# A change to a kernel

A Trainium2 kernel in Tile. Each change is traced through the code before it is run; then its result is given, and at the end why.

## The inputs

From the reference program:

~~~python
D_MODEL = 1024
BATCH = 1
SEQ = 256
DEPTH = 2
N_A_LAYERS = DEPTH // 2
N_B_LAYERS = DEPTH - N_A_LAYERS
LRU_WIDTH = D_MODEL
LRU_HEADS = 8
LRU_BLOCK = LRU_WIDTH // LRU_HEADS
CONV_WIDTH = 4
LRU_C = 8.0
ATTN_HEADS = 16
ATTN_HEAD_DIM = 64
ATTN_WIDTH = ATTN_HEADS * ATTN_HEAD_DIM
Q_BLOCK = 128
PEER_HEADS = 8
PEER_NKEYS = 128
PEER_EXPERTS = PEER_NKEYS * PEER_NKEYS
PEER_TOPK = 16
PEER_QDIM = 256
PEER_HALF = PEER_QDIM // 2
PEER_CHUNK = 128
PLE_DIM = 256
EPS = 1e-6
kernel_name = 'yoco_rglru_stickbreak_peer'
_drawn_inputs = setup_inputs
def setup_inputs(seed: int = 0) -> dict:
    key = jax.random.key(seed)
    ks = jax.random.split(key, 28)
    nrm = jax.random.normal
    f32 = jnp.float32
    a8 = jax.random.uniform(ks[9], (N_A_LAYERS, LRU_WIDTH), f32, 0.9, 0.999)
    a0 = a8 ** (1.0 / LRU_C)
    return {
        'x': nrm(ks[0], (BATCH, SEQ, D_MODEL), f32),
        'p': nrm(ks[1], (DEPTH, BATCH, SEQ, PLE_DIM), f32),
        'norm_mix': 1.0 + 0.02 * nrm(ks[2], (DEPTH, D_MODEL), f32),
        'a_w_in': nrm(ks[3], (N_A_LAYERS, D_MODEL, 2 * LRU_WIDTH), f32) * D_MODEL ** -0.5,
        'a_conv_w': nrm(ks[4], (N_A_LAYERS, CONV_WIDTH, LRU_WIDTH), f32) * CONV_WIDTH ** -0.5,
        'a_conv_b': 0.02 * nrm(ks[5], (N_A_LAYERS, LRU_WIDTH), f32),
        'a_w_r': nrm(ks[6], (N_A_LAYERS, LRU_HEADS, LRU_BLOCK, LRU_BLOCK), f32) * LRU_BLOCK ** -0.5,
        'a_w_i': nrm(ks[7], (N_A_LAYERS, LRU_HEADS, LRU_BLOCK, LRU_BLOCK), f32) * LRU_BLOCK ** -0.5,
        'a_b_r': 0.02 * nrm(ks[8], (N_A_LAYERS, LRU_WIDTH), f32),
        'a_b_i': 0.02 * nrm(ks[10], (N_A_LAYERS, LRU_WIDTH), f32),
        'a_lambda': jnp.log(a0) - jnp.log1p(-a0),
        'a_w_out': nrm(ks[11], (N_A_LAYERS, LRU_WIDTH, D_MODEL), f32) * LRU_WIDTH ** -0.5,
        'kv_norm': 1.0 + 0.02 * nrm(ks[12], (D_MODEL,), f32),
        'w_kv': nrm(ks[13], (D_MODEL, 2 * ATTN_WIDTH), f32) * D_MODEL ** -0.5,
        'b_w_q': nrm(ks[14], (N_B_LAYERS, D_MODEL, ATTN_WIDTH), f32) * D_MODEL ** -0.5,
        'b_w_o': nrm(ks[15], (N_B_LAYERS, ATTN_WIDTH, D_MODEL), f32) * ATTN_WIDTH ** -0.5,
        'norm_ffn': 1.0 + 0.02 * nrm(ks[16], (DEPTH, D_MODEL), f32),
        'peer_w_q': nrm(ks[17], (DEPTH, D_MODEL, PEER_HEADS * PEER_QDIM), f32) * D_MODEL ** -0.5,
        'peer_sub_keys': nrm(ks[18], (DEPTH, PEER_HEADS, 2, PEER_NKEYS, PEER_HALF), f32) * PEER_HALF ** -0.5,
        'peer_u': nrm(ks[19], (DEPTH, PEER_EXPERTS, D_MODEL), f32) * D_MODEL ** -0.5,
        'peer_v': nrm(ks[20], (DEPTH, PEER_EXPERTS, D_MODEL), f32) * (PEER_HEADS * PEER_TOPK) ** -0.5,
        'norm_ple': 1.0 + 0.02 * nrm(ks[21], (DEPTH, D_MODEL), f32),
        'ple_w_gate': nrm(ks[22], (DEPTH, D_MODEL, D_MODEL), f32) * D_MODEL ** -0.5,
        'ple_w_proj': nrm(ks[23], (DEPTH, PLE_DIM, D_MODEL), f32) * PLE_DIM ** -0.5,
        'final_norm': 1.0 + 0.02 * nrm(ks[24], (D_MODEL,), f32),
    }
def setup_inputs(seed=0):
    import zlib
    import numpy as np
    out = dict(_drawn_inputs(seed))
    spreads = {}
    factors = {'norm_mix': 5.044,
     'a_b_r': 8.0,
     'a_b_i': 8.0,
     'kv_norm': 5.493,
     'norm_ffn': 29.029,
     'norm_ple': 200.0,
     'final_norm': 23.282}
    for name, (base, spread) in spreads.items():
        noise = np.random.default_rng([zlib.crc32(name.encode()), seed]).standard_normal(out[name].shape)
        drawn = base * np.exp(spread * noise) if base else spread * noise
        out[name] = __import__('jax').numpy.asarray(drawn.astype(out[name].dtype))
    for name, factor in factors.items():
        out[name] = (out[name] * factor).astype(out[name].dtype)
    return out
~~~

## The kernel

This version passes the check below. Parts that the changes do not touch are left out, as marked.

~~~python
from contextlib import ExitStack
import concourse.bass as bass
import concourse.tile as tile
from concourse import mybir
from concourse._compat import with_exitstack
from concourse.masks import make_identity
F32 = mybir.dt.float32
F32R = mybir.dt.float32r
BF16 = mybir.dt.bfloat16
I32 = mybir.dt.int32
U32 = mybir.dt.uint32
AF = mybir.ActivationFunctionType
ALU = mybir.AluOpType
AX = mybir.AxisListType
PSUM = bass.MemoryType.PSUM
DRAM = bass.MemoryType.DRAM
P = 128
D = 1024
C = D // P
T = 256
DEPTH = 2
NK = 128
K = 16
HEADS = 8
TS = 128
QT = 4
NQ = (T - TS) // QT
PIECES = 16
EPS = 1e-6
LOWEST = -3.0e38
MASKED = -1.0e30
VECS = ["norm_mix0", "norm_mix1", "conv_w0", "conv_w1", "conv_w2", "conv_w3", "conv_b",
        "b_r", "b_i", "lam", "kv_norm", "norm_ffn0", "norm_ffn1", "norm_ple0", "norm_ple1",
        "final_norm"]
class Columns:
    def __init__(self, tiles):
        self.tiles = tiles
    def __getitem__(self, key):
        n = D // len(self.tiles)
        k = key[1].start // n
        return self.tiles[k][:, key[1].start - k * n:key[1].stop - k * n]
class Trunk:
    def __init__(self, ctx, tc, a):
        self.ctx, self.tc, self.nc, self.a = ctx, tc, tc.nc, a
        nc = self.nc
        self.const = ctx.enter_context(tc.tile_pool(name="const", bufs=1))
        self.hid = ctx.enter_context(tc.tile_pool(name="hid", bufs=1))
        self.raws = ctx.enter_context(tc.tile_pool(name="raws", bufs=3))
        self.halves = ctx.enter_context(tc.tile_pool(name="halves", bufs=3))
        self.small = ctx.enter_context(tc.tile_pool(name="small", bufs=1))
        self.dram = ctx.enter_context(tc.tile_pool(name="dram", bufs=1, space=DRAM))
        self.ps_acc = ctx.enter_context(tc.tile_pool(name="ps_acc", bufs=1, space=PSUM))
        self.ps_lin = ctx.enter_context(tc.tile_pool(name="ps_lin", bufs=2, space=PSUM))
        self.ps_misc = ctx.enter_context(tc.tile_pool(name="ps_misc", bufs=2, space=PSUM))
# ... lines 55 to 57 left out
        self.vec = c.tile([P, len(VECS), C], F32, name="vec")
        self.h = self.row_of(self.hid, "h")
        nc.sync.dma_start(self.vec, a["vecs"])
        self.ready = {}
        self.asked, self.cleared = [0] * DEPTH, [0] * DEPTH
        self.head = ExitStack()
        pool = self.head.enter_context(tc.tile_pool(name="head", bufs=1, side="right", reuse_waits="tile"))
        raw = [pool.tile([P, D // 2], F32, name=f"raw{k}") for k in range(2)]
# ... lines 66 to 74 left out
        self.mean = c.tile([P, 1], F32, name="mean")
        nc.vector.memset(self.mean, 1.0 / D)
        self.eps = c.tile([P, 1], F32, name="eps")
        nc.vector.memset(self.eps, EPS)
        self.least = c.tile([P, 1], F32, name="least")
        nc.vector.memset(self.least, 1.3e-35)
        self.ident = c.tile([P, P], F32, name="ident")
        make_identity(nc, self.ident)
        self.iota = c.tile([P, K], BF16, name="iota")
        nc.gpsimd.iota(self.iota, pattern=[[1, K]], base=0, channel_multiplier=0,
                       allow_small_or_imprecise_dtypes=True)
        self.pos = c.tile([P, 2], F32, name="pos")
        nc.gpsimd.iota(self.pos, pattern=[[P, 2]], base=0, channel_multiplier=1,
                       allow_small_or_imprecise_dtypes=True)
        self.ints = c.tile([P, NK], F32, name="ints")
        nc.gpsimd.iota(self.ints, pattern=[[1, NK]], base=0, channel_multiplier=0,
                       allow_small_or_imprecise_dtypes=True)
        self.zero = c.tile([P, 128], F32, name="zero")
        nc.vector.memset(self.zero, 0.0)
        self.G = [self.dram.tile([NK * NK * TS, 1], F32, name=f"G{l}") for l in range(DEPTH)]
    def row_of(self, pool, name):
        return [pool.tile([P, T], F32, name=f"{name}{i}") for i in range(C)]
    def uid(self, s):
        self.n += 1
        return f"{s}_{self.n}"
    def v(self, name, c):
        return self.vec[:, VECS.index(name), c:c + 1]
    def split(self, raw, hi, lo):
        self.copied = self.nc.scalar.copy(out=hi, in_=raw)
        self.lows.append(self.nc.vector.tensor_tensor(out=lo, in0=raw, in1=hi.bitcast(F32), op=ALU.subtract))
        return hi, lo
    def pair(self, pool, shape, tag, bufs=None):
        return [pool.tile(shape, F32R, tag=tag + k, name=self.uid(tag + k), bufs=bufs) for k in "HL"]
    def temp(self):
        return self.small.tile([P, T], F32, tag="temp", name=self.uid("temp"), bufs=2)
    def load(self, dst, src):
        with self.tc.issue_after(self.fetched.ins):
            self.nc.sync.dma_start(dst, src)
    def ahead(self, name, i, pool=None):
        self.ready[name, i] = self.fetch(name, i, pool)
    def fetch(self, name, i, pool=None):
        if (name, i) in self.ready:
            return self.ready.pop((name, i))
        raw = self.raws.tile([P, D], F32, tag="raw", name=self.uid("raw"))
        self.fetched = self.nc.sync.dma_start(raw, self.a[name][i])
        return self.split(raw, *self.pair(pool or self.halves, [P, D], "w"))
    def mm3(self, out, sH, sL, mH, mL, start, stop):
        mm = self.nc.tensor.matmul
        mm(out, lhsT=sH, rhs=mH, start=start, stop=False, skip_group_check=True)
        mm(out, lhsT=sH, rhs=mL, start=False, stop=False, skip_group_check=True)
        mm(out, lhsT=sL, rhs=mH, start=False, stop=stop, skip_group_check=True)
    def lin(self, name, i, xs, ps=None):
        wH, wL = self.fetch(name, i)
        if ps is None:
            ps = self.ps_lin.tile([P, T], F32, tag="lin", name=self.uid("lin"))
        for c in range(C):
            s = slice(c * P, (c + 1) * P)
            self.mm3(ps, wH[:, s], wL[:, s], xs[c][0], xs[c][1], c == 0, c == C - 1)
        return ps
    def lins(self, name, tiles, xs, ps=None, abreast=None):
        ps = ps or (lambda k: self.ps_lin.tile([P, T], F32, tag="lin", name=self.uid("lin")))
        n = abreast or 2
        first = [(self.fetch(name, i), ps(k)) for k, i in enumerate(tiles[:n])]
        for cs in ([c] for c in range(C)) if abreast else (range(C - 1), (C - 1,)):
            for (wH, wL), out in first:
                for c in cs:
                    s = slice(c * P, (c + 1) * P)
                    self.mm3(out, wH[:, s], wL[:, s], xs[c][0], xs[c][1], c == 0, c == C - 1)
        for _, out in first:
            yield out
        for k, i in enumerate(tiles[n:]):
            yield self.lin(name, i, xs, ps(k + n))
    def gain(self, pool, c, g, tag):
        hi, lo = self.pair(pool, [P, T], f"{tag}{c}")
        self.nc.scalar.activation(hi, self.h[c], AF.Copy, scale=self.v(g, c))
        self.lows.append(self.nc.vector.scalar_tensor_tensor(
            out=lo, in0=self.h[c], scalar=self.v(g, c), in1=hi.bitcast(F32), op0=ALU.mult, op1=ALU.subtract))
        return hi, lo
    def tally(self, pool, c, adder, tables=None):
        nc = self.nc
        if c == 0:
            self.tot = pool.tile([P, T], F32, tag="tot", name=self.uid("tot"))
        sq = pool.tile([P, T], F32, tag="sq", name=self.uid("sq"), bufs=2) if c else self.tot
        if c == C - 1:
            with self.tc.issue_after(tables.ins):
                tables = nc.scalar.preload_act_table_set("sqrt_and_others")
            with self.tc.issue_after(tables.ins):
                nc.scalar.activation(sq, self.h[c], AF.Square)
            adder = nc.vector
        else:
            nc.scalar.activation(sq, self.h[c], AF.Square)
        if c:
            adder.tensor_tensor(out=self.tot, in0=self.tot, in1=sq, op=ALU.add)
        if c < C - 1:
            return
        ps = self.ps_misc.tile([P, 512], F32, tag="misc", name=self.uid("ss"))
        for t in range(2):
            nc.tensor.matmul(ps[:, T + t:T + t + 1], lhsT=self.tot[:, t * P:(t + 1) * P], rhs=self.mean,
                             start=True, stop=True)
        r = self.small.tile([P, 2], F32, tag="r", name=self.uid("r"))
        self.sqrt = nc.scalar.activation(r, ps[:, T:T + 2], AF.Sqrt, bias=self.eps)
        nc.vector.reciprocal(r, r)
        for t in range(2):
            nc.tensor.matmul(ps[:, t * P:(t + 1) * P], lhsT=r[:, t:t + 1].to_broadcast([P, P]), rhs=self.ident,
                             start=True, stop=True)
        self.rstd = ps[:, :T], r
    def rstd_sb(self, pool):
        ps, r = self.rstd
        row = pool.tile([P, T], F32, tag="row", name=self.uid("row"))
        self.nc.scalar.copy(out=row, in_=ps)
        return row, r
    def add_h(self, c, ps):
        self.nc.vector.tensor_tensor(out=self.h[c], in0=self.h[c], in1=ps, op=ALU.add)
    def clear_some(self, l):
        self.asked[l] += 1
        if self.asked[l] % 3 and self.cleared[l] < PIECES:
            self.clear(l, self.cleared[l])
            self.cleared[l] += 1
    def clear(self, l, k):
        g = self.G[l].rearrange("(p k r f) one -> k p r (f one)", k=PIECES, p=NK, f=128)
        self.load(g[k], self.zero.unsqueeze(1).to_broadcast([P, NK * TS // PIECES // 128, 128]))
    def rglru(self):
        nc, a, tc = self.nc, self.a, self.tc
        V = nc.vector
        with ExitStack() as ph:
            pool = ph.enter_context(tc.tile_pool(name="lru", bufs=1, reuse_waits="tile"))
            gates = [pool.tile([P, 2, 2, P], F32, name=f"gates{i}") for i in range(C // 2)]
            G = nc.gpsimd
            lam = self.vec[:, VECS.index("lam"), :]
            tiny = lambda s: pool.tile([P, C], F32, name=self.uid(s))
            e, d, s, s2, acc, m = (tiny(k) for k in ("e", "d", "s", "s2", "acc", "m"))
# ... lines 206 to 209 left out
            for c in range(C):
                xs.append(self.gain(pool, c, "norm_mix0", "x"))
                self.tally(pool, c, V, last)
            row, _ = self.rstd_sb(pool)
            G.tensor_scalar(out=d, in0=e, scalar1=2.0, scalar2=None, op0=ALU.add)
            V.reciprocal(d, d)
            G.tensor_tensor(out=s, in0=e, in1=d, op=ALU.mult)
            G.tensor_tensor(out=s2, in0=s, in1=s, op=ALU.mult)
            G.tensor_scalar(out=acc, in0=s2, scalar1=1.0 / 21, scalar2=1.0 / 19, op0=ALU.mult, op1=ALU.add)
            for k in range(17, 0, -2):
                G.tensor_tensor(out=acc, in0=acc, in1=s2, op=ALU.mult)
                G.tensor_scalar(out=acc, in0=acc, scalar1=1.0 / k, scalar2=None, op0=ALU.add)
            G.tensor_tensor(out=acc, in0=acc, in1=s, op=ALU.mult)
            sp8, nsp8 = tiny("sp8"), tiny("nsp8")
            G.tensor_scalar(out=m, in0=m, scalar1=8.0, scalar2=None, op0=ALU.mult)
            G.tensor_scalar(out=acc, in0=acc, scalar1=16.0, scalar2=None, op0=ALU.mult)
            G.tensor_tensor(out=sp8, in0=acc, in1=m, op=ALU.add)
            G.tensor_scalar(out=nsp8, in0=sp8, scalar1=-1.0, scalar2=None, op0=ALU.mult)
            xc, rg, ig, av = (self.row_of(pool, k) for k in ("xc", "rg", "ig", "av"))
            spare = lambda k: self.ps_acc.tile([P, T], F32, tag=f"acc{k % 4}", name=self.uid("x"))
            lins = self.lins("w_in", range(C, 2 * C), xs, spare)
            for c in range(C):
                ps = next(lins)
                if c % 2 == 0:
                    if c + 1 < C:
                        self.ahead("w_in", C + c + 1)
                    self.load(gates[c // 2], a["w_gates"][c // 2])
                self.clear_some(0)
                o = xc[c]
                xb = pool.tile([P, T], F32, tag="xb", name=self.uid("xb"), bufs=2)
                V.tensor_tensor(out=xb, in0=ps, in1=row, op=ALU.mult)
                nc.scalar.activation(o, xb, AF.Identity, scale=self.v("conv_w3", c), bias=self.v("conv_b", c))
                for j in range(1, 4):
                    V.scalar_tensor_tensor(out=o[:, j:], in0=xb[:, :T - j], scalar=self.v(f"conv_w{3 - j}", c),
                                           in1=o[:, j:], op0=ALU.mult, op1=ALU.add)
                g = self.ps_misc.tile([P, 2, T], F32, tag="misc", name=self.uid("gate"))
                nc.tensor.matmul(g[:, 0], lhsT=gates[c // 2][:, c % 2, 0], rhs=o, start=True, stop=True)
                nc.tensor.matmul(g[:, 1], lhsT=gates[c // 2][:, c % 2, 1], rhs=o, start=True, stop=True)
                nc.scalar.activation(rg[c], g[:, 0], AF.Sigmoid, bias=self.v("b_r", c))
                last = nc.scalar.activation(ig[c], g[:, 1], AF.Sigmoid, bias=self.v("b_i", c))
            y = []
            for c in range(C):
                ps = self.lin("w_in", c, xs, self.ps_acc.tile([P, T], F32, tag=f"acc{c % 4}", name=self.uid("y")))
                self.clear_some(0)
                y.append(pool.tile([P, T], F32, name=f"y{c}"))
                V.tensor_tensor(out=y[c], in0=ps, in1=row, op=ALU.mult)
                r = rg[c]
                with tc.issue_after(last.ins):
                    nc.scalar.activation(av[c], r, AF.Exp, scale=nsp8[:, c:c + 1])
                    tanh = nc.scalar.activation(r, r, AF.Tanh, scale=sp8[:, c:c + 1])
                sq = pool.tile([P, T], F32, tag="asq", name=self.uid("asq"), bufs=2)
                G.tensor_tensor(out=sq, in0=av[c], in1=av[c], op=ALU.mult)
                V.scalar_tensor_tensor(out=r, in0=sq, scalar=1.0, in1=r, op0=ALU.add, op1=ALU.mult)
                G.tensor_tensor(out=ig[c], in0=ig[c], in1=xc[c], op=ALU.mult)
            for i in range(3):
                self.ahead("w_out", i, None if i else pool)
            for c in range(C):
                with tc.issue_after(tanh.ins):
                    sqrt = nc.scalar.activation(rg[c], rg[c], AF.Sqrt, bias=self.least)
            gs = []
            for c in range(-4, C):
                if c >= 0:
                    with tc.issue_after(sqrt.ins):
                        nc.scalar.activation(y[c], y[c], AF.Gelu_apprx_tanh)
                    V.tensor_tensor(out=y[c], in0=xc[c], in1=y[c], op=ALU.mult)
# ... lines 275 to 290 left out
    def attention(self):
        nc, a, V, tc = self.nc, self.a, self.nc.vector, self.tc
        with ExitStack() as ph:
            pool = ph.enter_context(tc.tile_pool(name="att", bufs=1, reuse_waits="tile"))
            work = ph.enter_context(tc.tile_pool(name="attw", bufs=2, reuse_waits="tile"))
            ntri = pool.tile([P, P], F32, name="ntri")
            nones = pool.tile([P, P], F32, name="nones")
            valid = pool.tile([P, P], F32, name="valid")
            hide = pool.tile([P, P], BF16, name="hide")
            identb = pool.tile([P, P], BF16, name="identb")
# ... lines 301 to 309 left out
            vv = pool.tile([P, 2, D], F32, name="vv")
# ... lines 311 to 316 left out
            spare = lambda k: self.ps_acc.tile([P, T], F32, tag=f"acc{k % 4}", name=self.uid("k"))
# ... lines 318 to 321 left out
            acc = [self.ps_acc.tile([P, 512], F32, tag=f"acc{i}", name=self.uid("acc")) for i in range(4)]
# ... lines 323 to 333 left out
            for g in range(C):
                ps = self.lin("w_qa", g, xq)
                self.clear_some(1)
                qT = work.tile([P, T], F32, tag="qT", name=self.uid("qT"))
                V.scalar_tensor_tensor(out=qT, in0=ps, scalar=0.125, in1=row, op0=ALU.mult, op1=ALU.mult)
                oT = self.temp()
                for j in range(2):
                    hs = slice(j * 64, (j + 1) * 64)
                    z = self.ps_misc.tile([P, 384], F32, tag="misc", name=self.uid("z"))
# ... lines 343 to 345 left out
                    sp = work.tile([P, 384], F32, tag="sp", name=self.uid("sp"))
# ... lines 347 to 357 left out
                    A = work.tile([P, 384], F32, tag="A", name=self.uid("A"))
                    exp = nc.scalar.activation(A, z, AF.Exp)
                    o = self.ps_acc.tile([P, 512], F32, tag=f"acc{j}", name=self.uid("o"))
# ... lines 361 to 375 left out
    def route(self, l, hd, pool, xs, r):
        nc, a, V = self.nc, self.a, self.nc.vector
        tl = lambda shape, dt, s, bufs=None: pool.tile(shape, dt, tag=s, name=self.uid(s), bufs=bufs)
        keys = tl([P, 2, NK], F32, "keys")
        self.load(keys, a[f"keys{l}"][:, 2 * hd:2 * hd + 2])
        ps_s = self.ps_acc.tile([P, 2, 2, NK], F32, tag=f"acc{hd % 4}", name=self.uid("ps_s"))
        if hd == 0:
            pss = list(self.lins(f"w_q{l}", range(2), xs))
        else:
            spare = lambda p: self.ps_acc.tile([P, T], F32, tag=f"acc{2 + p}", name=self.uid("q")) if hd == 1 else None
            pss = [self.lin(f"w_q{l}", 2 * hd + p, xs, spare(p)) for p in range(2)]
        for p in range(2):
            qT = self.small.tile([P, T], F32, tag="qT", name=self.uid("qT"), bufs=2)
            nc.scalar.copy(out=qT, in_=pss[p])
            for t in range(2):
                nc.tensor.matmul(ps_s[:, t, p], lhsT=qT[:, t * P:(t + 1) * P], rhs=keys[:, p],
                                 start=True, stop=True)
        S = ps_s
        sv, si = tl([P, 2, 2, K], F32, "sv"), tl([P, 2, 2, K], U32, "si")
        for t in range(2):
            for p in range(2):
                yield
                s, s2 = S[:, t, p], tl([P, NK], F32, "s2")
                V.max(out=sv[:, t, p, :8], in_=s)
                V.match_replace(out=s2, in_to_replace=sv[:, t, p, :8], in_values=s, imm_value=LOWEST)
                V.max(out=sv[:, t, p, 8:], in_=s2)
                V.max_index(out=si[:, t, p, :8], in_max=sv[:, t, p, :8], in_values=s)
                V.max_index(out=si[:, t, p, 8:], in_max=sv[:, t, p, 8:], in_values=s2)
        yield
        sif = tl([P, 2, 2, K], BF16, "sif")
        V.tensor_copy(out=sif, in_=si)
        cand, cand2 = tl([P, 2, 80], F32, "cand"), tl([P, 80], F32, "cand2")
        V.tensor_tensor(out=cand[:, :, :16], in0=sv[:, :, 1, :], in1=sv[:, :, 0, 0:1].to_broadcast([P, 2, 16]),
                        op=ALU.add)
        V.tensor_tensor(out=cand[:, :, 16:72].rearrange("p t (a b) -> p t a b", b=8),
                        in0=sv[:, :, 0, 1:8].unsqueeze(3).to_broadcast([P, 2, 7, 8]),
                        in1=sv[:, :, 1, 0:8].unsqueeze(2).to_broadcast([P, 2, 7, 8]), op=ALU.add)
        V.tensor_tensor(out=cand[:, :, 72:80], in0=sv[:, :, 0, 8:16],
                        in1=sv[:, :, 1, 0:1].to_broadcast([P, 2, 8]), op=ALU.add)
        cv, ci = tl([P, 2, K], F32, "cv"), tl([P, 2 * K], U32, "ci")
        for t in range(2):
# ... lines 417 to 422 left out
            if t == 0:
                yield
        yield
        gt, gs = tl([P, 2, K], F32, "gt"), tl([P, 2, 1], F32, "gs")
        V.tensor_tensor(out=gt, in0=cv, in1=cv[:, :, 0:1].to_broadcast([P, 2, K]), op=ALU.subtract)
        if r is not None:
            V.tensor_tensor(out=gt, in0=gt, in1=r.unsqueeze(2).to_broadcast([P, 2, K]), op=ALU.mult)
        nc.scalar.activation(gt, gt, AF.Exp)
        row, col = tl([P, 2 * K], U32, "row"), tl([P, 2 * K], U32, "col")
        V.tensor_scalar(out=row, in0=ci, scalar1=3, scalar2=None, op0=ALU.logical_shift_right)
        V.tensor_scalar(out=col, in0=ci, scalar1=7, scalar2=None, op0=ALU.bitwise_and)
        ab, tail, b8 = tl([P, 2 * K, 2], BF16, "ab"), tl([P, 2 * K], F32, "tail"), tl([P, 2 * K], F32, "b8")
        V.scalar_tensor_tensor(out=tail, in0=row, scalar=9.0, in1=col, op0=ALU.is_equal, op1=ALU.mult)
        V.tensor_scalar(out=b8, in0=row, scalar1=1.0, scalar2=8.0, op0=ALU.is_equal, op1=ALU.mult)
        V.tensor_scalar(out=ab[:, :, 0], in0=row, scalar1=-1.0, scalar2=0.0, op0=ALU.add, op1=ALU.max)
        V.tensor_tensor(out=ab[:, :, 0], in0=ab[:, :, 0], in1=tail, op=ALU.add)
        V.tensor_tensor(out=ab[:, :, 1], in0=col, in1=tail, op=ALU.subtract)
        V.tensor_tensor(out=ab[:, :, 1], in0=ab[:, :, 1], in1=b8, op=ALU.add)
        yield
        hot = tl([P, 4 * K, K], BF16, "hot")
        V.tensor_tensor(out=hot, in0=self.iota.unsqueeze(1).to_broadcast([P, 4 * K, K]),
                        in1=ab.rearrange("p k x -> p (k x)").unsqueeze(2).to_broadcast([P, 4 * K, K]),
                        op=ALU.is_equal)
        yield
        h4 = hot.rearrange("p (t k x) a -> p t k (x a)", t=2, x=2)
        V.tensor_tensor(out=h4, in0=h4,
                        in1=sif.rearrange("p t x a -> p t (x a)").unsqueeze(2).to_broadcast([P, 2, K, 2 * K]),
                        op=ALU.mult)
        yield
        ks = slice(hd * K, (hd + 1) * K)
        V.tensor_reduce(out=self.picks[:, :, ks].rearrange("p t k x -> p t (k x)"),
                        in_=hot.rearrange("p (t m) a -> p t m a", t=2), axis=AX.X, op=ALU.add)
        first, second = self.picks[:, 0, ks, 0], self.picks[:, 0, ks, 1]
        ef, ei = tl([P, K], F32, "ef"), self.places[:, ks]
        V.scalar_tensor_tensor(out=ef, in0=second, scalar=float(NK), in1=first, op0=ALU.mult, op1=ALU.add)
        V.tensor_scalar(out=ei, in0=ef, scalar1=float(TS), scalar2=self.pos[:, 0:1], op0=ALU.mult, op1=ALU.add)
        V.tensor_reduce(out=gs, in_=gt, axis=AX.X, op=ALU.add)
        V.reciprocal(gs, gs)
        V.tensor_tensor(out=self.shares[:, :, ks], in0=gt, in1=gs.to_broadcast([P, 2, K]), op=ALU.mult)
        assert self.cleared[l] == PIECES
        mates = []
        for k in range(hd * K, (hd + 1) * K):
            i = nc.gpsimd.indirect_dma_start(
                out=self.G[l][:, :], out_offset=bass.IndirectOffsetOnAxis(ap=self.places[:, k:k + 1], axis=0),
                in_=self.shares[:, 0, k:k + 1], in_offset=None, compute_op=ALU.add)
            for q in mates:
                self.tc.declare_no_dep(i.ins, q.ins, reason="a head's experts are distinct")
            mates.append(i)
        yield
    def turn_picks(self, pool):
        nc, V = self.nc, self.nc.vector
        ps = self.ps_acc.tile([P, 3, T - TS], F32, tag="acc3", name=self.uid("turn"))
        for i, src in enumerate((self.picks[:, 1, :, 0], self.picks[:, 1, :, 1], self.shares[:, 1])):
            nc.tensor.matmul(ps[:, i], lhsT=src, rhs=self.ident, start=True, stop=True)
        which = pool.tile([P, 2, T - TS], F32, name=self.uid("which"))
        gate = pool.tile([P, 2, T - TS], F32R, name=self.uid("gate"))
        nc.scalar.copy(out=which, in_=ps[:, :2])
        nc.scalar.copy(out=gate[:, 0], in_=ps[:, 2])
        V.tensor_tensor(out=gate[:, 1], in0=ps[:, 2], in1=gate[:, 0].bitcast(F32), op=ALU.subtract)
        self.which, self.gate = which, gate.bitcast(F32)
    def hots(self, pool, q):
        V = self.nc.vector
        ts = slice(q * QT, (q + 1) * QT)
        second = pool.tile([P, QT, NK], F32R, tag="second", name=self.uid("second"), bufs=2)
        V.tensor_tensor(out=second, in0=self.ints.unsqueeze(1).to_broadcast([P, QT, NK]),
                        in1=self.which[:, 1, ts].unsqueeze(2).to_broadcast([P, QT, NK]), op=ALU.is_equal)
        first = pool.tile([P, QT, 2, NK], F32R, tag="first", name=self.uid("first"), bufs=2)
        for j in range(QT):
            t = q * QT + j
            for x in range(2):
                V.tensor_scalar(out=first[:, j, x], in0=self.ints, scalar1=self.which[:, 0, t:t + 1],
                                scalar2=self.gate[:, x, t:t + 1], op0=ALU.is_equal, op1=ALU.mult)
        return second, first
    def bank_of_gates(self, q, hots, A, e):
        nc, V = self.nc, self.nc.vector
        second, first = hots
        ps = self.ps_acc.tile([P, QT, NK], F32, tag=f"acc{q % 4}", name=self.uid("gates"))
        for j in range(QT):
            for x in range(2):
                nc.tensor.matmul(ps[:, j], lhsT=second[:, j], rhs=first[:, j, x], start=j == 0 and x == 0,
                                 stop=x == 1, skip_group_check=True)
        ps = ps.rearrange("p j e -> p e j")
        ts = slice(TS + q * QT, TS + (q + 1) * QT)
        V.tensor_tensor(out=A[:, :e, ts], in0=A[:, :e, ts], in1=ps[:, :e], op=ALU.mult)
        nc.scalar.copy(out=A[:, e:, ts], in_=ps[:, e:])
    def before_peer(self):
        self.early_pool, self.first_pool = ExitStack(), ExitStack()
        self.early, self.first = (st.enter_context(self.tc.tile_pool(name=n, bufs=1, side="right", reuse_waits="tile"))
                                  for st, n in ((self.early_pool, "early"), (self.first_pool, "first")))
        self.x0 = []
    def peer(self, l):
        nc, a, V, tc = self.nc, self.a, self.nc.vector, self.tc
        NB, TAIL, NX = 4, 2, 2
        self.side = side = ExitStack()
        with ExitStack() as ph:
            ph.enter_context(self.early_pool)
            early = self.early
            with ExitStack() as up:
                pool = up.enter_context(tc.tile_pool(name="up", bufs=1, reuse_waits="tile"))
                self.picks = pool.tile([P, 2, HEADS * K, 2], F32, name=self.uid("picks"))
                self.shares = pool.tile([P, 2, HEADS * K], F32, name=self.uid("shares"))
                self.places = pool.tile([P, HEADS * K], I32, name=self.uid("places"))
                stage = up.enter_context(ExitStack())
                rt = stage.enter_context(tc.tile_pool(name="route", bufs=1, reuse_waits="tile"))
                with self.first_pool:
                    row, r = self.rstd
                    heads = [self.route(l, hd, rt, self.x0, r) for hd in range(NX)]
                    next(heads[0])
                    xs = []
                    for c in range(C):
                        x = self.temp()
                        V.scalar_tensor_tensor(out=x, in0=self.h[c], scalar=self.v(f"norm_ffn{l}", c),
                                               in1=row, op0=ALU.mult, op1=ALU.mult)
                        xs.append(self.split(x, *self.pair(pool, [P, T], f"x{c}")))
                    for hd in heads[1:]:
                        next(hd)
                acts = ph.enter_context(tc.tile_pool(name="acts", bufs=1, side="right", reuse_waits="tile"))
                A = acts.tile([P, NK, T], F32, name=self.uid("act"))
                while self.cleared[l] < PIECES:
                    self.clear_some(l)
                heads += [self.route(l, hd, rt, xs, None) for hd in range(NX, HEADS)]
                pieces = (hd for hd in heads for _ in hd)
                made, done, begun = [], 0, None
                for e in range(NK):
                    if begun is None and e >= 4:
                        for _ in range(2):
                            with tc.issue_after(self.lows[-1].ins):
                                if next(pieces, None) is None:
                                    begun = begun or e
                        if begun:
                            stage.close()
                            rt = stage.enter_context(tc.tile_pool(name="hots", bufs=1, reuse_waits="tile"))
                            with tc.issue_after(self.lows[-1].ins):
                                self.turn_picks(rt)
                    bank = self.ps_misc.tile([P, T], F32, tag="misc", name=self.uid("u")) if e % 4 > 1 else None
                    ps = self.lin(f"u{l}", e, xs, bank)
                    if begun:
                        with tc.issue_after(self.lows[-1].ins):
                            for hots in made:
                                self.bank_of_gates(NQ - 1 - done, hots, A, e)
                                done += 1
                            until = min(NQ, NQ * (e - begun + 1) // (NK - 3 - begun))
                            made = [self.hots(rt, NQ - 1 - q) for q in range(done, until)]
                    split = T - QT * done
                    if done:
                        g = rt.tile([P, T - TS], F32, tag="gelu", name=self.uid("gelu"), bufs=2)[:, :QT * done]
                        nc.scalar.activation(g, ps[:, split:], AF.Gelu_apprx_tanh)
                    gelu = nc.scalar.activation(A[:, e, :split], ps[:, :split], AF.Gelu_apprx_tanh)
                    if done:
                        V.tensor_tensor(out=A[:, e, split:], in0=g, in1=A[:, e, split:], op=ALU.mult)
                assert done == NQ
            acc = [self.ps_acc.tile([P, 2, T], F32, tag=f"acc{i}", name=self.uid("acc")) for i in range(4)]
            proj_pool = side.enter_context(tc.tile_pool(name="proj", bufs=1, reuse_waits="tile"))
            late = ph.enter_context(tc.tile_pool(name="late", bufs=3, reuse_waits="tile"))
            def gates(e):
                pool = late if e else early
                gt = pool.tile([P, NB, TS], F32, tag="gt", name=self.uid("gt"))
                self.load(gt, self.G[l].rearrange("(p e t) one -> p e (t one)", p=NK, t=TS)[:, e:e + NB])
                return gt
            ahead, tail = gates(0), []
            for e in range(NK):
                if e % NB == 0:
                    gt, ahead = ahead, gates(e + NB) if e + NB < NK else None
                gp = early if e < 2 else late
                with tc.issue_after(self.lows[-3].ins):
                    V.tensor_tensor(out=A[:, e, :TS], in0=A[:, e, :TS], in1=gt[:, e % NB], op=ALU.mult)
                wH, wL = self.split(A[:, e], *self.pair(gp, [P, T], "a", 2 if e < 2 else None))
                tail.append((e, self.fetch(f"v{l}", e), (wH, wL)))
                if NK - TAIL <= e < NK - 1:
                    continue
                for b in range(4):
                    for k, (vH, vL), (wH, wL) in tail:
                        for c in (2 * b, 2 * b + 1):
                            s = slice(c * P, (c + 1) * P)
                            self.mm3(acc[b][:, c % 2], vH[:, s], vL[:, s], wH, wL,
                                     k == 0 and c % 2 == 0, k == NK - 1)
                tail = []
        self.nextx = side.enter_context(tc.tile_pool(name="nextx", bufs=1, reuse_waits="tile"))
        self.xk, self.ys = [], []
        with ExitStack() as ph:
            pool = ph.enter_context(tc.tile_pool(name="ple", bufs=1, reuse_waits="tile"))
# ... lines 604 to 607 left out
            for c in range(C):
                self.add_h(c, acc[c // 2][:, c % 2])
                xs.append(self.gain(pool, c, f"norm_ple{l}", "x"))
                self.tally(pool, c, nc.gpsimd, gelu)
            row, _ = self.rstd_sb(pool)
            spare = lambda k: self.ps_acc.tile([P, T], F32, tag=f"acc{k % 4}", name=self.uid("gate"))
            lins = self.lins(f"w_gate{l}", range(C), xs, spare)
            gated = []
            helper = lambda c: V if c >= (C - 3 if l == DEPTH - 1 else C - 1) else nc.gpsimd
            for c in range(C + 1):
                if c < C:
                    g = pool.tile([P, T], F32, tag="gate", name=self.uid("gate"), bufs=3)
                    V.tensor_tensor(out=g, in0=next(lins), in1=row, op=ALU.mult)
                    sig = nc.scalar.activation(g, g, AF.Sigmoid)
                    gated.append(g)
                if c:
                    self.add_h(c - 1, gated[c - 1])
# ... lines 625 to 632 left out
    def after_ple(self, l, c):
        if l == 0:
            self.xk.append(self.gain(self.nextx, c, "kv_norm", "xk"))
        else:
            y = self.nextx.tile([P, T], F32, name=f"y{c}")
            self.nc.vector.tensor_scalar(out=y, in0=self.h[c], scalar1=self.v("final_norm", c), scalar2=None,
                                         op0=ALU.mult)
            self.ys.append(y)
    def proj(self, l, pool):
        nc = self.nc
        raw = self.raws.tile([P, D], F32, tag="raw", name=self.uid("praw"))[:, :2 * T]
# ... lines 644 to 647 left out
        for c in range(C):
            ps = self.ps_lin.tile([P, T], F32, tag="lin", name=self.uid("proj"))
# ... lines 650 to 654 left out
    def finish(self):
        r, _ = self.rstd
        with self.tc.tile_pool(name="fin", bufs=1, reuse_waits="tile") as pool:
            for c in range(0, C, 2):
                y = pool.tile([P, 2, T], F32, name=f"y{c}")
                for k in range(2):
                    self.nc.vector.tensor_tensor(out=y[:, k], in0=self.ys[c + k], in1=r, op=ALU.mult)
                self.nc.sync.dma_start(self.a["out"][:, c:c + 2], y)
        self.side.close()
    def run(self):
        self.rglru()
        self.peer(0)
        self.attention()
        self.peer(1)
        self.finish()
@with_exitstack
def trunk(ctx, tc, a):
    Trunk(ctx, tc, a).run()
# ... lines 673 to 675 left out
    def chunks(v):
        return v.reshape(C, P).T
    def tiles(w):
        k, n = w.shape
        t = w.reshape(k // P, P, n // P, P).transpose(2, 1, 0, 3)
        return np.ascontiguousarray(t).reshape(n // P, P, k)
# ... lines 682 to 705 left out
def kernel(**inputs):
# ... lines 707 to 711 left out
    a = {k: nc.dram_tensor(k, v.shape, mybir.dt.from_np(v.dtype), kind="ExternalInput").ap()
         for k, v in arrays.items()}
    a["out"] = nc.dram_tensor("out", (P, C, T), F32, kind="ExternalOutput").ap()
# ... lines 715 to 720 left out
~~~

## The check

Each version is built for the chip and then run in the instruction-level simulator with its race detector on. The run must end, and the outputs must be finite and agree with the reference within bounds. A version can fail by a data race, a semaphore race, a deadlock, NaN or inf, wrong values, a read of memory that it has not written, or a refusal by the build. The simulator fills memory that was never written with NaN and refuses most reads of bytes that still belong to an earlier tile. Tile gives a tile its slot at its first write; tiles of one tag take their slots in the order in which the code first writes them, while other ready work may be reordered; a deadlock over slots is found when the kernel is built.

## Change 1, to the kernel above

~~~diff
--- before.py
+++ after.py
@@ -22,7 +22,10 @@
 NK = 128
 K = 16
 HEADS = 8
-TS = 128
+NG, NJ = 6, 8
+X = NG * NJ
+TS = P + X
+LATE = 3
 QT = 4
 NQ = (T - TS) // QT
 PIECES = 16
@@ -83,8 +86,11 @@
         self.iota = c.tile([P, K], BF16, name="iota")
         nc.gpsimd.iota(self.iota, pattern=[[1, K]], base=0, channel_multiplier=0,
                        allow_small_or_imprecise_dtypes=True)
-        self.pos = c.tile([P, 2], F32, name="pos")
-        nc.gpsimd.iota(self.pos, pattern=[[P, 2]], base=0, channel_multiplier=1,
+        self.pos = c.tile([P, 1], F32, name="pos")
+        nc.gpsimd.iota(self.pos, pattern=[[P, 1]], base=0, channel_multiplier=1,
+                       allow_small_or_imprecise_dtypes=True)
+        self.more = c.tile([P, X], F32, name="more")
+        nc.gpsimd.iota(self.more, pattern=[[1, X]], base=P, channel_multiplier=0,
                        allow_small_or_imprecise_dtypes=True)
         self.ints = c.tile([P, NK], F32, name="ints")
         nc.gpsimd.iota(self.ints, pattern=[[1, NK]], base=0, channel_multiplier=0,
@@ -92,6 +98,8 @@
         self.zero = c.tile([P, 128], F32, name="zero")
         nc.vector.memset(self.zero, 0.0)
         self.G = [self.dram.tile([NK * NK * TS, 1], F32, name=f"G{l}") for l in range(DEPTH)]
+        self.turned = [[self.dram.tile([P, X], dt, name=f"turned{k}{l}") for k, dt in enumerate((I32, F32))]
+                       for l in range(DEPTH)]
     def row_of(self, pool, name):
         return [pool.tile([P, T], F32, name=f"{name}{i}") for i in range(C)]
     def uid(self, s):
@@ -193,6 +201,7 @@
     def clear(self, l, k):
         g = self.G[l].rearrange("(p k r f) one -> k p r (f one)", k=PIECES, p=NK, f=128)
         self.load(g[k], self.zero.unsqueeze(1).to_broadcast([P, NK * TS // PIECES // 128, 128]))
+        assert NK * TS % (PIECES * 128) == 0
     def rglru(self):
         nc, a, tc = self.nc, self.a, self.tc
         V = nc.vector
@@ -455,40 +464,72 @@
         first, second = self.picks[:, 0, ks, 0], self.picks[:, 0, ks, 1]
         ef, ei = tl([P, K], F32, "ef"), self.places[:, ks]
         V.scalar_tensor_tensor(out=ef, in0=second, scalar=float(NK), in1=first, op0=ALU.mult, op1=ALU.add)
-        V.tensor_scalar(out=ei, in0=ef, scalar1=float(TS), scalar2=self.pos[:, 0:1], op0=ALU.mult, op1=ALU.add)
+        V.tensor_scalar(out=ei, in0=ef, scalar1=float(TS), scalar2=self.pos, op0=ALU.mult, op1=ALU.add)
         V.tensor_reduce(out=gs, in_=gt, axis=AX.X, op=ALU.add)
         V.reciprocal(gs, gs)
         V.tensor_tensor(out=self.shares[:, :, ks], in0=gt, in1=gs.to_broadcast([P, 2, K]), op=ALU.mult)
+        if hd < HEADS - LATE:
+            self.scatter(l, hd)
+        yield
+    def scatter(self, l, hd):
         assert self.cleared[l] == PIECES
         mates = []
         for k in range(hd * K, (hd + 1) * K):
-            i = nc.gpsimd.indirect_dma_start(
+            i = self.nc.gpsimd.indirect_dma_start(
                 out=self.G[l][:, :], out_offset=bass.IndirectOffsetOnAxis(ap=self.places[:, k:k + 1], axis=0),
                 in_=self.shares[:, 0, k:k + 1], in_offset=None, compute_op=ALU.add)
             for q in mates:
                 self.tc.declare_no_dep(i.ins, q.ins, reason="a head's experts are distinct")
+            for q, _ in self.mores:
+                self.tc.declare_no_dep(i.ins, q.ins, reason="other positions")
             mates.append(i)
-        yield
+        self.firsts += mates
+    def scatter_more(self, l, hd):
+        for g in range(NG):
+            i = self.nc.gpsimd.indirect_dma_start(
+                out=self.G[l][:, :], out_offset=bass.IndirectOffsetOnAxis(ap=self.place2[:, hd, g:g + 1], axis=0),
+                in_=self.gate2[:, hd, g:g + 1], in_offset=None, compute_op=ALU.add)
+            for q in self.firsts:
+                self.tc.declare_no_dep(i.ins, q.ins, reason="other positions")
+            for q, round in self.mores:
+                if round != g:
+                    self.tc.declare_no_dep(i.ins, q.ins, reason="other positions")
+            if hd:
+                before = mybir.DependencyInfo(mybir.DependencyClass.Sync, mybir.DependencyReason.DATA)
+                self.tc.add_manual_dep(i.ins, self.mores[-NG][0].ins.name, before, reason="the same positions")
+            self.mores.append((i, g))
+    def turn_more(self, l, pool, turned):
+        V = self.nc.vector
+        place = pool.tile([P, X], I32, name=self.uid("tplace"))
+        ef, gate = self.which[:, 1, :X], self.gate[:, 0, :X]
+        V.scalar_tensor_tensor(out=ef, in0=self.which[:, 1, :X], scalar=float(NK), in1=self.which[:, 0, :X],
+                               op0=ALU.mult, op1=ALU.add)
+        V.scalar_tensor_tensor(out=place, in0=ef, scalar=float(TS), in1=self.more, op0=ALU.mult, op1=ALU.add)
+        V.tensor_copy(out=gate, in_=turned[:, 2, :X])
+        for src, via, dst in ((place, self.turned[l][0], self.place2), (gate, self.turned[l][1], self.gate2)):
+            self.load(via[:, :], src)
+            self.load(dst, via.rearrange("(h k) (j g) -> (k j) h g", h=HEADS, g=NG))
     def turn_picks(self, pool):
         nc, V = self.nc, self.nc.vector
-        ps = self.ps_acc.tile([P, 3, T - TS], F32, tag="acc3", name=self.uid("turn"))
+        ps = self.ps_acc.tile([P, 3, P], F32, tag="acc3", name=self.uid("turn"))
         for i, src in enumerate((self.picks[:, 1, :, 0], self.picks[:, 1, :, 1], self.shares[:, 1])):
             nc.tensor.matmul(ps[:, i], lhsT=src, rhs=self.ident, start=True, stop=True)
-        which = pool.tile([P, 2, T - TS], F32, name=self.uid("which"))
-        gate = pool.tile([P, 2, T - TS], F32R, name=self.uid("gate"))
+        which = pool.tile([P, 2, P], F32, name=self.uid("which"))
+        gate = pool.tile([P, 2, P], F32R, name=self.uid("gate"))
         nc.scalar.copy(out=which, in_=ps[:, :2])
-        nc.scalar.copy(out=gate[:, 0], in_=ps[:, 2])
-        V.tensor_tensor(out=gate[:, 1], in0=ps[:, 2], in1=gate[:, 0].bitcast(F32), op=ALU.subtract)
+        nc.scalar.copy(out=gate[:, 0, X:], in_=ps[:, 2, X:])
+        V.tensor_tensor(out=gate[:, 1, X:], in0=ps[:, 2, X:], in1=gate[:, 0, X:].bitcast(F32), op=ALU.subtract)
         self.which, self.gate = which, gate.bitcast(F32)
+        return ps
     def hots(self, pool, q):
         V = self.nc.vector
-        ts = slice(q * QT, (q + 1) * QT)
+        ts = slice(X + q * QT, X + (q + 1) * QT)
         second = pool.tile([P, QT, NK], F32R, tag="second", name=self.uid("second"), bufs=2)
         V.tensor_tensor(out=second, in0=self.ints.unsqueeze(1).to_broadcast([P, QT, NK]),
                         in1=self.which[:, 1, ts].unsqueeze(2).to_broadcast([P, QT, NK]), op=ALU.is_equal)
         first = pool.tile([P, QT, 2, NK], F32R, tag="first", name=self.uid("first"), bufs=2)
         for j in range(QT):
-            t = q * QT + j
+            t = X + q * QT + j
             for x in range(2):
                 V.tensor_scalar(out=first[:, j, x], in0=self.ints, scalar1=self.which[:, 0, t:t + 1],
                                 scalar2=self.gate[:, x, t:t + 1], op0=ALU.is_equal, op1=ALU.mult)
@@ -522,6 +563,9 @@
                 self.picks = pool.tile([P, 2, HEADS * K, 2], F32, name=self.uid("picks"))
                 self.shares = pool.tile([P, 2, HEADS * K], F32, name=self.uid("shares"))
                 self.places = pool.tile([P, HEADS * K], I32, name=self.uid("places"))
+                self.place2 = pool.tile([P, HEADS, NG], I32, name=self.uid("place2"))
+                self.gate2 = pool.tile([P, HEADS, NG], F32, name=self.uid("gate2"))
+                self.firsts, self.mores = [], []
                 stage = up.enter_context(ExitStack())
                 rt = stage.enter_context(tc.tile_pool(name="route", bufs=1, reuse_waits="tile"))
                 with self.first_pool:
@@ -553,7 +597,12 @@
                             stage.close()
                             rt = stage.enter_context(tc.tile_pool(name="hots", bufs=1, reuse_waits="tile"))
                             with tc.issue_after(self.lows[-1].ins):
-                                self.turn_picks(rt)
+                                self.turn_more(l, rt, self.turn_picks(rt))
+                            late = list(range(HEADS - LATE, HEADS))
+                            for hd in range(HEADS):
+                                if late:
+                                    self.scatter(l, late.pop(0))
+                                self.scatter_more(l, hd)
                     bank = self.ps_misc.tile([P, T], F32, tag="misc", name=self.uid("u")) if e % 4 > 1 else None
                     ps = self.lin(f"u{l}", e, xs, bank)
                     if begun:
~~~

### Trace

1. Hunks in order.
- Constants: `X` = 48, `TS` = 176, `NQ` = 20, `LATE` = 3.
- `pos` becomes [P,1]; new `more` [P,48].
- DRAM tiles `turned[l]` [P,48], I32 and F32; `G` grows.
- `clear`: an assert.
- `route`: scatter moved into `scatter`, heads 0–4 at once; new `scatter_more` and `turn_more` (writes into `which` and `gate`, four DMAs).
- `turn_picks`: shapes [P,3,P], gate columns 48 onward; `hots` offset by 48.
- `peer`: tiles `place2`, `gate2`; lists `firsts`, `mores`.
- `peer`: at `begun`, `turn_more`, then late scatters interleaved with `scatter_more`.

2. Counts. 128·176 = 22528 = 11·2048, so the assert holds and `clear` writes r = 11 rows per piece. `gates` loads [P,4,176] through `t=TS`. `bank_of_gates` covers columns 176..255 in 20 groups of 4. `hots` reads `which` columns 48+4q.., last 124..127, which is position 128+124 = 252, matching `TS + 19*4` = 252. `until` reaches 20 at e = 124 and `done` at e = 125. With `begun`, `split` = 256−4·done falls to 176. `g` is [P,80]. `turn` is 3·128·4 = 1536 B, inside one bank.

3. Indices. `pos` holds the partition number, so tile 0 uses e·176+p. After the turn, partition = hd·16+k and column c = position 128+c. `place` = (second·128+first)·176 + 128 + c. The maximum is 16383·176+175 = 2,883,583 = size−1, below 2^24, so the fp32 arithmetic is exact. In `ef`, output and `in0` are the same elements, and both inputs start at partition 0. `hots` reads only columns ≥ 48, so the overwritten `which[:, 1, :X]` is not used again.

4. The reshape `"(h k) (j g) -> (k j) h g"`. Row strides: h = 16·48 = 768, k = 48, j = 6, g = 1. Since k's stride 48 = 8·6, `(k j)` merges into 128 steps of 6. It is on the DRAM side, and the SBUF side keeps partitions in dim 0. Each run is 6 elements, 24 B. Dtypes match on both DMAs (I32 to I32, F32 to F32), so the sync queue does not need to cast. `via` is a DRAM pool tile: the read-back follows the write by Tile's tracking, with no declaration removing that edge.

5. Uniqueness in one `scatter_more` DMA (hd, g): partition k·8+j holds position 128+6j+g and the k-th expert. Positions differ over j; experts differ over k within a head. The Trainium skill, "DMA: Bandwidth & Descriptors", requires unique indices in one scatter, and this meets it. Different g give positions different mod 6. `firsts` touch positions below 128, `mores` 128..175. All "other positions" declarations are true.

6. Same g, different heads can hit one element. The same page says accumulating DMAs on the same bytes lose additions unless the later waits on the earlier's semaphore. At (hd, g), `mores` has 6·hd+g entries, so `mores[-6]` is (hd−1, g): for hd=1, g=0 index 0; for hd=7, g=5 index 41 = (6,5). The edge is `Sync`, so each g forms a completion chain across heads.

7. Are the `firsts` still ordered head to head? Before the change each DMA of a head followed the earlier writers of `G`. Issue order now: heads 0–4, scatter(5), more(0), scatter(6), more(1), scatter(7), more(2..7). Scatter(5) follows head 4 directly, as before. Scatter(6) follows more(0), which wrote the whole `G[l][:, :]` access pattern last, and it declares no dependence on those six. No manual edge ties head 6 to head 5, although both can add to the same (expert, position < 128). The question is whether more(0), declared independent of head 5, displaces head 5 in the access history.

8. Test against the passing code. There, DMA k of head h is declared independent of its mates, yet must follow all 16 DMAs of head h−1, and head 0's must follow all 16 clear pieces. If a full-tile write simply displaced earlier writers, k = 1 would see only k = 0 and lose that edge. That version passes the race detector, which suggests, without showing it, that a declared-independent writer leaves the history in place there. The same reasoning gives head 6 its edges to head 5. It also gives (1,0) an edge to (0,0), which makes the manual edge redundant on this reading. Its presence hints that ordering across an interleaved independent writer was not relied on for `mores`, and `firsts` have no such line. The Trainium skill does not say how the history is pruned; the suspicion stays possible, not shown.

9. More(0) against the clears. It is independent of every first, so a direct edge to the `clear` DMAs must come from retained history. It also reads `place2`, which depends on `picks` of all heads through `turn_picks`, but that data does not depend on the clears. A direct edge rests on the mechanism of step 8. The clears are issued from the sync queue long before, and the `turned` loads come later on that queue; issue order there is not completion order.

10. Readers of `G`. `gates(0)` reads `G` after the e loop and has no declared exemption, so it waits on the recorded writers, including the last heads of both kinds.

11. The `gate` tile. It is allocated F32R; `self.gate` is the F32 view. `V.tensor_copy(out=gate, in_=turned[:, 2, :X])` writes F32 from PSUM into columns 0..47 of row 0, then the DMA reads it as F32. `gate` never feeds a matmul: `hots` uses it as pointer scalars, at columns ≥ 48 only. The shares are unrounded. `gate[:, 1, :X]` is never written and never read. ScalarE and VectorE both read the `acc3` tile; Tile serializes two engines on one bank within a tensor. `turn_more` is traced before `bank_of_gates` with q = 19 reallocates `acc3`, whose first write waits for the release.

12. Lifetimes and space. `places`, `shares`, `place2`, `gate2` live in `up`, which outlasts `stage.close()`, so the late scatters read live tiles. `mores` is reset per layer before any `scatter`. Growth per partition: `gt` 2048 → 2816 B, three in `late` and one in `early`, about 3 KiB; `more`, `place2`, `gate2`, `tplace` 192 B each. The total cannot be formed, since pool lines in `__init__`, `proj` and `peer` are left out. `A` stays 128 KiB.

13. GpSimd queue: 48 more indirect DMAs per layer. Each depends for its data only on earlier-traced work, so these dependencies form no cycle. `G` and `turned` are fully written before use.

14. Weighing. Shapes, indices, uniqueness and written bytes close. The riskiest new access is scatter(6) and scatter(7) on `G` across the interleaved `scatter_more`, with more(0) against the clears next. No printed line orders them explicitly; step 8 takes it that retained history would order them. The same-position chain is closed by `add_manual_dep`. A data race is the first alternative, lack of SBUF the second. The forecast is a pass, with moderate confidence.

Verdict before the run: it passes the check (chance of passing: 57 in 100).

### Result

The version failed with a data race.

~~~text
RaceCondition: Single-core race (core 0)
READ(G1_142) without proper synchronization with prior op WRITE(G1_142) that updates DMASW5_49 to 544, but this READ only waited on DMASW5_49 >= 528. Both are SDMA packets (numbered per (queue, engine) ring, over the whole run, in the order their producers registered them): prior is packet #269 on SWDGE queue 0 (qPoolDynamic) engine 5; current is packet #276 on SWDGE queue 0 (qPoolDynamic) engine 5: same ring (engine 5), but no packet from #269 up to (not including) #276 carries DMB, and a bit on the later packet itself orders nothing before it. Remedy: DMB on the earlier packet (or one betwee [cut]
Prior Instruction I-17451 :  PL DMACopy wait:S[DMASW5_49]>=528 out=[dt.float32@G1_142_set:[[1, 2883584], [1, 1]]] in=[dt.float32@shares_2197_14435_set+93:[[256, 128], [1, 1]], dt.int32@places_2198_14436_set+93:[[128, 128], [1, 1]], R[Pool_last_index_17449]] queue=qPoolDynamic mode=Copy oob_is_err=True cce_op=AluOpType.add single_packet=False ant_dge_precooked=False  update:S[DMASW5_49]+=16
Current Instruction I-17490 :  PL DMACopy wait:S[DMASW4_49]>=544 out=[dt.float32@G1_142_set:[[1, 2883584], [1, 1]]] in=[dt.float32@shares_2197_14435_set+100:[[256, 128], [1, 1]], dt.int32@places_2198_14436_set+100:[[128, 128], [1, 1]], R[Pool_last_index_17488]] queue=qPoolDynamic mode=Copy oob_is_err=True cce_op=AluOpType.add single_packet=False ant_dge_precooked=False  update:S[DMASW4_49]+=16
~~~

## Trying a fix

Step 7 found it. `shares+93` is head 5 (80..95), `shares+100` head 6 (96..111). Seven DMAs apart, DMASW5 then DMASW4: waiting on DMASW4 leaves DMASW5 >= 544 uncovered. Heads 6 and 7 each need every DMA ordered behind the previous head. The message's remedy is cut.

~~~diff
--- before.py
+++ after.py
@@ -483,4 +483,8 @@
             for q, _ in self.mores:
                 self.tc.declare_no_dep(i.ins, q.ins, reason="other positions")
+            if self.mores:
+                before = mybir.DependencyInfo(mybir.DependencyClass.Sync, mybir.DependencyReason.DATA)
+                for q in self.firsts[-K:]:
+                    self.tc.add_manual_dep(i.ins, q.ins.name, before, reason="the same positions")
             mates.append(i)
         self.firsts += mates
~~~

`self.firsts[-K:]` holds the previous head's 16 DMAs until the loop ends, so heads 6 and 7 form a completion chain back to head 5, which still follows head 4 directly. The edges point backwards in the code, so no cycle forms, and no tile grows. The same slip between `mores` is already closed by their manual edge. Layer 0 ran past its clears and reads of `G` without a report; layer 1's later accesses and the output values remain unseen. Chance of passing: 84 in 100.

The patched version passed the check.

The run confirms that the completion edges from heads 6 and 7 to all 16 DMAs of the previous head remove the report, with finite outputs that agree with the reference; the patched version was not run on a chip. The patch cures the fault. It gives up the unordered overlap between late heads; the interleaving with `scatter_more` stays. Head 7's half of the patch was not tested alone.

## Why change 1 failed

The rule comes from the Trainium skill, "DMA: Bandwidth & Descriptors": an accumulating DMA must wait for the semaphore of an earlier DMA on the same bytes, even on one ring, or an addition can be lost. On a chip this version could lose one where head 6 or 7 picks an expert that the head before it also picked at the same position below 128.

In the original kernel the only exempted writers of `G` were mates inside one head, none from another group stood between heads, and Tile's inferred edges ordered the heads. How Tile drops those edges is not printed.

The trace in hindsight. Step 7 found the pair: "No manual edge ties head 6 to head 5". Step 8 then argued "The same reasoning gives head 6 its edges to head 5", and step 14 forecast a pass on that. It assumed that Tile's handling of exempted mates inside one head extends to a foreign group, exempted both ways, between two heads. The original kernel has no such case.

The printed code pointed the other way: `scatter_more` carries `add_manual_dep` for "the same positions" across an interleaved `scatter`, and `scatter` has no counterpart. Step 8 noticed this yet called that edge redundant, which is unsupported. Scatter(7) against head 6 has the same gap, not reported. Step 7 also gave the order in which the code traces the DMAs as the "Issue order"; the packet numbers suggest that head 6 was issued before more(0).

Steps 9 and 10 lean on the same retained-history reading. The second suspicion, more(0) against the clears, gets no line in the repair, and the race detector raised nothing against it in the patched version. The counts in steps 2, 3 and 6 recount correctly.

To carry over. When a change interleaves two families of accumulating DMAs on one DRAM tile and declares them independent both ways, check that each family still has a completion order from one colliding group to the next, and add an explicit edge where Tile's inferred one is not shown to survive. A manual edge on one family and none on the other is a sign of such a gap.
